# A change to a kernel

A Trainium2 kernel in Tile. Each change is traced through the code before it is run; then its result is given, and at the end why.

## The inputs

From the reference program:

~~~python
D_MODEL = 1024
BATCH = 1
SEQ = 1024
DEPTH = 1
GRID_W = 64
N_HEADS = 8
HEAD_DIM = 64
ATTN_WIDTH = N_HEADS * HEAD_DIM
CONV_WIDTH = D_MODEL // 2
CONV_K = 3
WIN_ROWS_MAX = 8
WIN_COLS = 16
Q_COL_BLOCK = 16
KEY_COL_SPAN = 32
D_FF = 4 * D_MODEL
EPS = 1e-6
NEG_INF = -1e30
PROJ_SPLITS = [ATTN_WIDTH, ATTN_WIDTH, ATTN_WIDTH, CONV_WIDTH, CONV_WIDTH, CONV_WIDTH, D_MODEL]
PROJ_WIDTH = 3 * ATTN_WIDTH + 3 * CONV_WIDTH + 2 * D_MODEL
kernel_name = "hybrid_natten2d_shortconv_gated_encoder"
_drawn_inputs = setup_inputs
def setup_inputs(seed: int = 0) -> dict:
    key = jax.random.key(seed)
    ks = jax.random.split(key, 16)
    f32 = jnp.float32
    def nrm(k, shape, scale):
        return jax.random.normal(k, shape, f32) * scale
    return {
        "x": nrm(ks[0], (BATCH, SEQ, D_MODEL), 1.0),
        "norm1_g": 1.0 + nrm(ks[1], (DEPTH, D_MODEL), 0.02),
        "w_in": nrm(ks[2], (DEPTH, D_MODEL, PROJ_WIDTH), D_MODEL ** -0.5),
        "q_norm_g": 1.0 + nrm(ks[3], (DEPTH, HEAD_DIM), 0.02),
        "k_norm_g": 1.0 + nrm(ks[4], (DEPTH, HEAD_DIM), 0.02),
        "rpb": nrm(ks[5], (DEPTH, N_HEADS, 2 * WIN_ROWS_MAX - 1, 2 * WIN_COLS - 1), 0.5),
        "conv_w": nrm(ks[6], (DEPTH, CONV_K, CONV_WIDTH), CONV_K ** -0.5),
        "w_attn_branch": nrm(ks[7], (DEPTH, ATTN_WIDTH, D_MODEL), ATTN_WIDTH ** -0.5),
        "w_conv_branch": nrm(ks[8], (DEPTH, CONV_WIDTH, D_MODEL), CONV_WIDTH ** -0.5),
        "w_o": nrm(ks[9], (DEPTH, D_MODEL, D_MODEL), D_MODEL ** -0.5),
        "norm2_g": 1.0 + nrm(ks[10], (DEPTH, D_MODEL), 0.02),
        "w_mlp_in": nrm(ks[11], (DEPTH, D_MODEL, D_FF), D_MODEL ** -0.5),
        "w_mlp_out": nrm(ks[12], (DEPTH, D_FF, D_MODEL), D_FF ** -0.5),
    }
def setup_inputs(seed=0):
    import zlib
    import numpy as np
    out = dict(_drawn_inputs(seed))
    spreads = {}
    factors = {'norm1_g': 2.842, 'q_norm_g': 22.906, 'k_norm_g': 28.354, 'norm2_g': 12.19, 'rpb': 34.065}
    for name, (base, spread) in spreads.items():
        noise = np.random.default_rng([zlib.crc32(name.encode()), seed]).standard_normal(out[name].shape)
        drawn = base * np.exp(spread * noise) if base else spread * noise
        out[name] = __import__('jax').numpy.asarray(drawn.astype(out[name].dtype))
    for name, factor in factors.items():
        out[name] = (out[name] * factor).astype(out[name].dtype)
    return out
~~~

## The kernel

This version passes the check below.

~~~python
from contextlib import ExitStack
from itertools import islice
import numpy as np
import concourse.bass as bass
import concourse.tile as tile
from concourse import mybir
from concourse.bass_isa import ReduceOp
from concourse._compat import with_exitstack
F32 = mybir.dt.float32
F16 = mybir.dt.float16
I32 = mybir.dt.int32
AF = mybir.ActivationFunctionType
OP = mybir.AluOpType
AX = mybir.AxisListType.X
D = 1024
S = 1024
H = 8
HD = 64
FF = 4096
EPS = 1e-6
NEG = -1e30
EXP = 0x7F800000
@with_exitstack
def encoder_block(ctx: ExitStack, tc: tile.TileContext, x, g1, w_in, gq, gk, rel, masks, conv_w,
                  w_a, w_b, w_o, g2, w_1, w_2, out):
    nc = tc.nc
    V, A, G, T, SP = nc.vector, nc.scalar, nc.gpsimd, nc.tensor, nc.sync
    base = ctx.enter_context(tc.tile_pool(name="base", bufs=1))
    rawp = ctx.enter_context(tc.tile_pool(name="rawp", bufs=5))
    wsp = ctx.enter_context(tc.tile_pool(name="wsp", bufs=2))
    psum = ctx.enter_context(tc.tile_pool(name="psum", bufs=2, space=bass.MemoryType.PSUM))
    ctx.enter_context(tc.manual_schedule())
    def bank(tag):
        return psum.tile([128, 512], F32, name="ps_" + tag, tag=tag)
    def bank16(tag):
        return psum.tile([128, 1024], F16, name="ps16_" + tag, tag=tag)
    ring, rc = ["d", "s", "o", "t"], [0]
    def anybank():
        rc[0] += 1
        return bank(ring[rc[0] % 4])
    sc = base.tile([128, 512], F32, name="sc")
    sci = sc.bitcast(I32)
    area = {"keep": [0, 0, 128], "prep": [128, 128, 224], "tmp": [224, 224, 512]}
    def cols_of(kind, n):
        a = area[kind]
        if a[1] + n > a[2]:
            assert kind != "keep"
            a[1] = a[0]
        a[1] += n
        return slice(a[1] - n, a[1])
    def keep(n=1):
        return cols_of("keep", n)
    def tmp(n=1):
        return cols_of("tmp", n)
    def at(c, i, n=1):
        return slice(c.start + i, c.start + i + n)
    def mul(a, b, out=None):
        out = out or tmp(a.stop - a.start)
        V.tensor_tensor(sc[:, out], sc[:, a], sc[:, b], op=OP.mult)
        return out
    def pow2(mx, top, s, inv, floor=True):
        if floor:
            V.tensor_scalar(sc[:, mx], sc[:, mx], 1e-30, None, op0=OP.max)
            yield
        V.tensor_scalar(sci[:, inv], sci[:, mx], EXP, None, op0=OP.bitwise_and)
        yield
        V.tensor_scalar(sci[:, s], sci[:, inv], -1.0, float((254 + top) << 23), op0=OP.mult, op1=OP.add)
        V.tensor_scalar(sci[:, inv], sci[:, inv], 1.0, float(-top * (1 << 23)), op0=OP.mult, op1=OP.add)
        yield
    fg, bg = [], []
    def advance(g):
        try:
            next(g)
            return True
        except StopIteration:
            return False
    def step(n=1):
        for _ in range(n):
            for g in list(fg):
                if not advance(g):
                    fg.remove(g)
    def tick(n=1):
        for _ in range(n):
            while bg and not advance(bg[0]):
                bg.pop(0)
    def drain():
        while fg:
            step()
    def flush():
        while bg:
            tick()
            step()
    late = []
    def unit(mms, post=None, steps=0, ticks=0):
        for ps, l, r, a, b in mms:
            T.matmul(ps, l, r, start=a, stop=b)
        settle()
        if post:
            late.append(post)
        for i in range(max(steps, ticks)):
            if i < steps:
                step()
            if i < ticks:
                tick()
    def settle():
        while late:
            late.pop(0)()
    wpool = {"ws": wsp}
    loads, loaded, done, vhome = [], [0], [0], []
    def load_upto(n):
        while loaded[0] < min(n, len(loads)):
            ch, p = loads[loaded[0]]
            loaded[0] += 1
            t = rawp.tile([128, 1024], F32, name="raw")
            k, w = ch.widths[p]
            for o, n1, src in ch.srcs[p]:
                SP.dma_start(t[:, :k * w].rearrange("p (k w) -> p k w", k=k)[:, :, o:o + n1], src)
            ch.raw.append(t)
    class Chunk:
        def __init__(self, srcs, widths, tag="ws", rows=None, half=None):
            self.srcs, self.tag, self.rows, self.widths = srcs, tag, rows, widths
            self.raw, self.ready, self.half = [], rows is None, half
        def prep(self):
            n = len(self.widths)
            nk = sum(k for k, _ in self.widths)
            rm, a, b, s = (cols_of("prep", i) for i in (nk, 1, 1, 1))
            self.inv = keep()
            o = 0
            for p, (k, w) in enumerate(self.widths):
                V.tensor_reduce(sc[:, at(rm, o, k)], self.raw[p][:, :k * w].rearrange("p (k w) -> p k w", k=k),
                                axis=AX, op=OP.max, apply_absolute_value=True)
                o += k
                yield
            if self.rows is not None:
                while not self.ready:
                    yield
                mul(rm, self.rows, rm)
                yield
            V.tensor_reduce(sc[:, a], sc[:, rm], axis=AX, op=OP.max)
            G.partition_all_reduce(sc[:, b], sc[:, a], 128, ReduceOp.max)
            yield
            yield from pow2(b, 14, s, self.inv)
            if self.rows is not None:
                V.tensor_scalar(sc[:, rm], sc[:, self.rows], sc[:, s], None, op0=OP.mult)
                yield
            tot = sum(k * w for k, w in self.widths)
            if self.half is not None:
                if not self.half:
                    vhome.append(wsp.tile([128, 2, 2, tot], F16, name="w16_v", tag="ws"))
                self.parts = vhome[0][:, self.half]
            else:
                self.parts = wpool[self.tag].tile([128, 2, tot], F16, name="w16_" + self.tag, tag=self.tag)
            f = o = 0
            todo = []
            for p, (k, w) in enumerate(self.widths):
                if self.rows is None:
                    todo.append((p, [(0, k * w, s.start)], f))
                else:
                    todo.append((p, [(i * w, w, rm.start + o + i) for i in range(k)], f))
                f += k * w
                o += k
            prev = None
            for it in todo + [None]:
                if prev:
                    p, parts, f = prev
                    for o, m, c in parts:
                        V.scalar_tensor_tensor(self.parts[:, 1, f + o:f + o + m], self.raw[p][:, o:o + m],
                                               sc[:, c:c + 1], self.parts[:, 0, f + o:f + o + m],
                                               op0=OP.mult, op1=OP.subtract)
                    done[0] += 1
                    load_upto(done[0] + 5)
                if it:
                    p, parts, f = it
                    for o, m, c in parts:
                        A.activation(self.parts[:, 0, f + o:f + o + m], self.raw[p][:, o:o + m], AF.Copy,
                                     scale=sc[:, c:c + 1])
                prev = it
                yield
    def push(*chunks):
        for ch in chunks:
            bg.append(ch.prep())
    def tiles_of(w):
        return w.rearrange("(k p) c -> p k c", p=128)
    win, wo, wa, wb, w1, w2 = (tiles_of(w) for w in (w_in, w_o, w_a, w_b, w_1, w_2))
    def cols(w, cs, kp=2):
        srcs = []
        for p in range(8 // kp):
            o, l = 0, []
            for c, n in cs:
                l.append((o, n, w[:, kp * p:kp * p + kp, c:c + n]))
                o += n
            srcs.append(l)
        return srcs, [(kp, sum(n for _, n in cs))] * (8 // kp)
    rowsA, rowsB, rowsM = keep(4), keep(4), keep(8)
    rowsH = [keep(4) for _ in range(8)]
    cV = [Chunk(*cols(win, [(1024 + 256 * j, 256)], 4), half=j) for j in range(2)]
    cQ, cK = (Chunk(*cols(win, [(c, 512)])) for c in (0, 512))
    cConv = [Chunk(*cols(win, [(2048 + 128 * j, 128), (2560 + 128 * j, 128), (1536 + 128 * j, 128)]))
             for j in range(4)]
    cG = [Chunk(*cols(win, [(3072 + 256 * j, 256), (4096 + 256 * j, 256)])) for j in range(4)]
    cA = [Chunk([[(0, 256, wa[:, :, 256 * j:256 * j + 256])]], [(4, 256)], "wa", rowsA) for j in range(4)]
    cB = [Chunk([[(0, 256, wb[:, :, 256 * j:256 * j + 256])]], [(4, 256)], "wb", rowsB) for j in range(4)]
    cO = [Chunk(*cols(wo, [(512 * j, 512)]), rows=rowsM) for j in range(2)]
    c1 = [Chunk(*cols(w1, [(512 * j, 512)])) for j in range(8)]
    c2 = [Chunk([[(0, 1024, w2[:, 4 * j + k:4 * j + k + 1, :])] for k in range(4)], [(1, 1024)] * 4,
                rows=rowsH[j]) for j in range(8)]
    order = cV + [cQ, cK] + cConv
    for j in range(4):
        order += [cG[j], cA[j], cB[j]]
    order += cO + [c1[0], c1[1], c2[0]]
    for j in range(2, 8):
        order += [c1[j], c2[j - 1]]
    order += [c2[7]]
    for ch in order:
        for p in range(len(ch.widths)):
            loads.append((ch, p))
    pqk, pln = ExitStack(), ExitStack()
    wqk = pqk.enter_context(tc.tile_pool(name="pqk", bufs=2, side="right"))
    w1p = pln.enter_context(tc.tile_pool(name="pln", bufs=2, side="right"))
    xt = {}
    def load_x(b):
        xt[b] = w1p.tile([128, D], F32, name="xt", bufs=3)
        SP.dma_start(xt[b], x[b * 128:(b + 1) * 128, :])
    def bcast(dst, src, n):
        SP.dma_start(dst, bass.AP(tensor=src.tensor, offset=src.offset, ap=[[0, 128], [1, n]]))
    gt = w1p.tile([128, D], F32, name="gt", bufs=1)
    gqk = base.tile([128, 2, HD], F32, name="gqk")
    cw = base.tile([128, 4, 3], F32, name="cw")
    mk = base.tile([128, 2, 384], F32, name="mk")
    load_x(0)
    bcast(gt, g1, D)
    load_upto(2)
    load_x(1)
    load_upto(4)
    load_x(2)
    bcast(gqk[:, 0], gq, HD)
    bcast(gqk[:, 1], gk, HD)
    load_upto(5)
    SP.dma_start(cw, conv_w)
    SP.dma_start(mk, masks)
    idi = base.tile([128, 128], I32, name="idi")
    ident = base.tile([128, 128], F16, name="ident")
    G.iota(idi, pattern=[[1, 128]], base=0, channel_multiplier=-1)
    V.tensor_scalar(ident, idi, 0.0, None, op0=OP.is_equal)
    UT = base.tile([128, 2, 8, S], F16, name="uT", tag="U")
    QD = base.tile([128, 4, 2, 2, S], F16, name="qD", tag="Q")
    KD = base.tile([128, 8, S], F16, name="kD", tag="K")
    VT = base.tile([128, 8, 2, 512], F16, name="vT", tag="V")
    def gain(g, top, s, inv):
        m = tmp()
        V.tensor_reduce(sc[:, m], g, axis=AX, op=OP.max, apply_absolute_value=True)
        yield
        V.tensor_scalar(sc[:, m], sc[:, m], 2.0 ** -20, None, op0=OP.max)
        yield
        yield from pow2(m, top, s, inv, floor=False)
    def rstd(ss, n, y):
        k = ss.stop - ss.start
        v, q = tmp(k), tmp(k)
        V.tensor_scalar(sc[:, v], sc[:, ss], 1.0 / n, EPS, op0=OP.mult, op1=OP.add)
        A.activation(sc[:, q], sc[:, v], AF.Sqrt)
        yield
        V.reciprocal(sc[:, y], sc[:, q])
        yield
        V.scalar_tensor_tensor(sc[:, q], sc[:, y], -0.5, sc[:, y], op0=OP.mult, op1=OP.mult)
        yield
        mul(q, v, q)
        yield
        V.scalar_tensor_tensor(sc[:, y], sc[:, q], 1.5, sc[:, y], op0=OP.add, op1=OP.mult)
        yield
    def ln_vec(pool, xin, g, s, res, eng):
        us = pool.tile([128, D], F32, name="us")
        ss, y = tmp(), tmp()
        A.activation(us, xin, AF.Square, accum_out=sc[:, ss])
        yield
        yield from rstd(ss, D, y)
        mul(y, s, y)
        yield
        V.scalar_tensor_tensor(us, xin, sc[:, y], g, op0=OP.mult, op1=OP.mult)
        u16 = pool.tile([128, 2, D], F16, name="u16")
        A.activation(u16[:, 0], us, AF.Copy)
        yield
        eng.tensor_tensor(u16[:, 1], us, u16[:, 0], op=OP.subtract)
        res.append(u16)
    def ln_trans(u16, b, dst):
        for s in range(2):
            pt = bank16("t")
            for k in range(8):
                T.transpose(pt[:, k * 128:(k + 1) * 128], u16[:, s, k * 128:(k + 1) * 128], ident)
            o = dst[:, s, :, b * 128:(b + 1) * 128]
            i = pt.rearrange("p (k t) -> p k t", k=8)
            if s == 0:
                A.activation(o, i, AF.Copy)
            else:
                V.tensor_copy(o, i)
    PASSES = ((0, 0), (0, 1), (1, 0))
    def group(ps, pairs):
        return [(ps, l, r, i == 0, i == len(pairs) - 1) for i, (l, r) in enumerate(pairs)]
    def tok_mms(ps, act, b, ch, nk, w, c, n=512):
        return group(ps, [(act(sa, k)[:, b * 128:(b + 1) * 128], ch.parts[:, sw, k * w + c:k * w + c + n])
                          for k in range(nk) for sa, sw in PASSES])
    def ch_mms(ps, act, half, ch, nk, w, c):
        return group(ps, [(ch.parts[:, sw, k * w + c:k * w + c + 128], act(sa, k)[:, half * 512:half * 512 + 512])
                          for k in range(nk) for sw, sa in PASSES])
    actU = lambda s, k: UT[:, s, k]
    su, isu = keep(), keep()
    sgq, isgq, sgk, isgk = (keep() for _ in range(4))
    u16 = [[] for _ in range(8)]
    fg.append(gain(gt, 9, su, isu))
    fg.append(ln_vec(w1p, xt[0], gt, su, u16[0], G))
    step(5)
    push(cV[0])
    while fg:
        step(1)
        tick(1)
    fg.append(ln_vec(w1p, xt[1], gt, su, u16[1], G))
    ln_trans(u16[0][0], 0, UT)
    while bg:
        tick()
        step()
    drain()
    load_x(3)
    push(cV[1])
    fg.append(gain(gqk[:, 0], 11, sgq, isgq))
    fg.append(gain(gqk[:, 1], 11, sgk, isgk))
    def v_unit(b, j, steps, ticks):
        ps = bank("ds"[j])
        def post():
            hi, lo = (VT[:, b, s, 256 * j:256 * j + 256] for s in range(2))
            A.activation(hi, ps[:, :256], AF.Copy, scale=2.0 ** -20)
            V.scalar_tensor_tensor(lo, ps[:, :256], 2.0 ** -20, hi, op0=OP.mult, op1=OP.subtract)
        unit(tok_mms(ps[:, :256], actU, b, cV[j], 8, 256, 0, 256), post, steps, ticks)
    for b in range(8):
        if b + 2 < 8:
            fg.append(ln_vec(w1p, xt[b + 2], gt, su, u16[b + 2], G))
        v_unit(b, 0, 5, 4)
        if b == 1:
            flush()
            push(cQ)
            v_unit(0, 1, 2, 1)
        if b + 1 < 8:
            while not u16[b + 1]:
                step()
            ln_trans(u16[b + 1][0], b + 1, UT)
        if b >= 1:
            v_unit(b, 1, 5, 2)
        if b + 4 < 8:
            load_x(b + 4)
    drain()
    flush()
    pln.close()
    base2 = ctx.enter_context(tc.tile_pool(name="base2", bufs=1))
    BT = base2.tile([128, 2, 4, S], F16, name="bT", tag="B")
    pbias = ExitStack()
    wbias = pbias.enter_context(tc.tile_pool(name="pbias", bufs=2))
    cpos, cneg, cinv = keep(), keep(), keep()
    mul(isgq, isgk, cpos)
    mul(sgq, sgk, cinv)
    V.tensor_scalar(sc[:, cneg], sc[:, cpos], -0.125, None, op0=OP.mult)
    V.tensor_scalar(sc[:, cpos], sc[:, cpos], 0.125, None, op0=OP.mult)
    V.tensor_scalar(sc[:, cinv], sc[:, cinv], 8.0, None, op0=OP.mult)
    def bias_load(p):
        t = wbias.tile([128, 2, 3, 128], F32, name="bias")
        for r in range(16):
            o = (15 - r) * 8
            SP.dma_start(t[8 * r:8 * r + 8], rel[:, 2 * p:2 * p + 2, :, o:o + 128])
        m = wbias.tile([128, 2, 384], F32, name="biasm")
        return t, m
    def bias_make(t, m, e):
        te = t[:, e].rearrange("p b k -> p (b k)")
        V.scalar_tensor_tensor(te, te, sc[:, cinv], mk[:, 0], op0=OP.mult, op1=OP.add)
        G.tensor_tensor(m[:, e], te, mk[:, 1], op=OP.add)
    bias = {0: bias_load(0)}
    def qk_vec(ps, inv, g, sg, kind, res):
        qs = wqk.tile([128, 512], F32, name="qs", bufs=2)
        sq = wqk.tile([128, 512], F32, name="sq", bufs=1)
        A.activation(qs, ps, AF.Copy, scale=sc[:, inv])
        A.activation(sq, qs, AF.Square)
        yield
        ss, y = tmp(8), tmp(8)
        V.tensor_reduce(sc[:, ss], sq.rearrange("p (h d) -> p h d", h=8), axis=AX, op=OP.add)
        yield
        yield from rstd(ss, HD, y)
        V.tensor_scalar(sc[:, y], sc[:, y], sc[:, sg], None, op0=OP.mult)
        yield
        q3 = qs.rearrange("p (h d) -> p h d", h=8)
        V.tensor_tensor(q3, q3, sc[:, y][:, :, None].to_broadcast([128, 8, HD]), op=OP.mult)
        yield
        V.tensor_tensor(q3, q3, g[:, None, :].to_broadcast([128, 8, HD]), op=OP.mult)
        if kind == "q":
            t = wqk.tile([128, 2, 8, HD], F16, name="q16")
            hi, lo = t[:, 0], t[:, 1]
        else:
            t = wqk.tile([128, 8, 2, HD], F16, name="k16")
            hi, lo = t[:, :, 0], t[:, :, 1]
        A.activation(hi, q3, AF.Copy)
        yield
        V.tensor_tensor(lo, q3, hi, op=OP.subtract)
        res.append(t)
    def q_trans(t, b):
        pt = bank16("t")
        p4 = pt.rearrange("p (a s t) -> p a s t", a=4, s=2)
        for a in range(4):
            for s in range(2):
                T.transpose(p4[:, a, s], t[:, s, 2 * a:2 * a + 2].rearrange("p h d -> p (h d)"), ident)
        tok = slice(b * 128, (b + 1) * 128)
        def post():
            A.activation(QD[0:64, :, 0, :, tok], p4[0:64], AF.Copy)
            V.tensor_copy(QD[64:128, :, 1, :, tok], p4[64:128])
        late.append(post)
    def k_trans(t, b):
        pt = bank16("t")
        for h in range(8):
            T.transpose(pt[:, h * 128:(h + 1) * 128], t[:, h].rearrange("p s d -> p (s d)"), ident)
        late.append(lambda: A.activation(KD[:, :, b * 128:(b + 1) * 128],
                                         pt.rearrange("p (h t) -> p h t", h=8), AF.Copy))
    def dup():
        for a in range(4):
            A.dma_start(QD[64:128, a, 0], QD[0:64, a, 0])
            A.dma_start(QD[0:64, a, 1], QD[64:128, a, 1])
    q16 = {}
    todo = [("q", b) for b in range(8)] + [("k", b) for b in range(8)]
    def finish_qk(n):
        kind, b = todo[n]
        while not q16[n]:
            step()
        (q_trans if kind == "q" else k_trans)(q16.pop(n)[0], b)
    iqk = {}
    for n, (kind, b) in enumerate(todo):
        ch = cQ if kind == "q" else cK
        if b == 0:
            iqk[kind] = mul(isu, ch.inv, keep())
            push(cK if kind == "q" else cConv[0])
        ps = bank("do"[n % 2])
        q16[n] = []
        def post(ps=ps, kind=kind, n=n):
            fg.append(qk_vec(ps, iqk[kind], gqk[:, 0 if kind == "q" else 1], sgq if kind == "q" else sgk,
                             kind, q16[n]))
        unit(tok_mms(ps, actU, b, ch, 8, 512, 0), post, 6, 3)
        if n >= 3:
            finish_qk(n - 3)
        if n == 11:
            dup()
        if n in (5, 6):
            bias_make(*bias[0], n - 5)
        if b == 7:
            flush()
    settle()
    conv_ready = {}
    def conv_start(j):
        ch = cConv[j]
        ch.iv = mul(isu, ch.inv, keep())
        ch.cwj = cols_of("prep", 3)
        V.tensor_scalar(sc[:, ch.cwj], cw[:, j], sc[:, ch.iv], None, op0=OP.mult)
    conv_start(0)
    first = [bank("o"), bank("o")]
    for half in range(2):
        unit(ch_mms(first[half], actU, half, cConv[0], 8, 384, 0), None, 8, 0)
        finish_qk(13 + half)
    while not q16[15]:
        step()
    settle()
    finish_qk(15)
    settle()
    drain()
    pqk.close()
    p2 = ExitStack()
    w2p = p2.enter_context(tc.tile_pool(name="p2", bufs=2))
    def perm(t, half=None):
        v = t.rearrange("p (r b c) -> p b r c", r=16, b=8)
        return v if half is None else v[:, 4 * half:4 * half + 4]
    def conv_post(j, g, half, ps, d):
        ch = cConv[j]
        p3 = ps.rearrange("p (b r c) -> p b r c", b=4, r=16)
        if g == 0:
            if half == 0:
                d["z"] = w2p.tile([128, S + 2], F32, name="z", bufs=1)
                G.memset(d["z"][:, 0:1], 0.0)
                G.memset(d["z"][:, S + 1:S + 2], 0.0)
            A.activation(perm(d["z"][:, 1:S + 1], half), p3, AF.Copy, scale=sc[:, ch.iv])
            return
        if g == 1:
            zn = perm(d["z"][:, 1:S + 1], half)
            V.tensor_tensor(zn, p3, zn, op=OP.mult)
            if half == 1:
                yield
                z, c = d["z"], ch.cwj
                cv = d["cv"] = w2p.tile([128, S], F32, name="cv", bufs=1)
                A.activation(cv, z[:, 0:S], AF.Copy, scale=sc[:, at(c, 0)])
                yield
                V.scalar_tensor_tensor(cv, z[:, 1:S + 1], sc[:, at(c, 1)], cv, op0=OP.mult, op1=OP.add)
                yield
                V.scalar_tensor_tensor(cv, z[:, 2:S + 2], sc[:, at(c, 2)], cv, op0=OP.mult, op1=OP.add)
                yield
            return
        cv = d["cv"]
        V.tensor_tensor(perm(cv, half), p3, perm(cv, half), op=OP.mult)
        if half == 1:
            conv_tail.append(conv_split(j, cv))
    def conv_split(j, cv):
        ch = cConv[j]
        m, s, inv = tmp(), tmp(), tmp()
        V.tensor_reduce(sc[:, m], cv, axis=AX, op=OP.max, apply_absolute_value=True)
        yield
        yield from pow2(m, 14, s, inv)
        mul(inv, ch.iv, at(rowsB, j))
        V.tensor_scalar(cv, cv, sc[:, s], None, op0=OP.mult)
        yield
        bh, bl = (BT[:, w, j].rearrange("p (b r c) -> p b r c", b=8, r=16) for w in range(2))
        A.activation(bh, perm(cv), AF.Copy)
        yield
        V.tensor_tensor(bl, perm(cv), bh, op=OP.subtract)
    def conv_mms(j, skip=None):
        d = {}
        for g in range(3):
            for half in range(2):
                if skip and g == 0:
                    ps = skip[half]
                else:
                    ps = bank("d")
                    yield from ch_mms(ps, actU, half, cConv[j], 8, 384, 128 * g)
                conv_q.append(conv_post(j, g, half, ps, d))
    conv_q, conv_live, conv_tail = [], [], []
    def conv_step(n):
        for _ in range(n):
            while conv_live and not advance(conv_live[0]):
                conv_live.pop(0)
            if conv_tail and not advance(conv_tail[0]):
                conv_tail.pop(0)
    steps = [(p, i, e) for p in range(4) for i in range(8) for e in range(2)]
    N = len(steps)
    st, obank = {}, {}
    def rng(i):
        lo, hi = max(i - 1, 0), min(i + 1, 7)
        return lo, hi - lo + 1
    def at_qk(s):
        p, i, e = steps[s]
        lo, nb = rng(i)
        ps = bank("s")
        for w in range(2):
            T.matmul(ps[:, :nb * 128], QD[:, p, e, w, i * 128:(i + 1) * 128],
                     KD[:, 2 * p + e, lo * 128:(lo + nb) * 128], start=w == 0, stop=w == 1)
        st[s] = {"ps": ps, "n": nb * 128}
    def at_max(s):
        p, i, e = steps[s]
        d = st[s]
        t, m = bias[p]
        if 0 < i < 7:
            bm = m[:, e]
        else:
            bm = (t[:, e, 1:3] if i == 0 else t[:, e, 0:2]).rearrange("p b k -> p (b k)")
        z = d["z"] = w2p.tile([128, 384], F32, name="sz", bufs=4)
        d["mx"] = tmp()
        V.tensor_tensor_reduce(z[:, :d["n"]], d["ps"][:, :d["n"]], bm, 1.0, -3.0e38, OP.add, OP.max,
                               accum_out=sc[:, d["mx"]])
    def at_exp(s):
        d = st[s]
        nm = tmp()
        d["sm"] = tmp()
        V.tensor_scalar(sc[:, nm], sc[:, d["mx"]], sc[:, cneg], None, op0=OP.mult)
        z = d["z"][:, :d["n"]]
        A.activation(z, z, AF.Exp, scale=sc[:, cpos], bias=sc[:, nm], accum_out=sc[:, d["sm"]])
    def at_recip(s):
        d = st[s]
        d["r"] = tmp()
        V.reciprocal(sc[:, d["r"]], sc[:, d["sm"]])
    def at_hi(s):
        d = st[s]
        n = d["n"]
        V.tensor_scalar(sc[:, d["r"]], sc[:, d["r"]], 2.0 ** 14, None, op0=OP.mult)
        d["P"] = w2p.tile([128, 2, 384], F16, name="P16", bufs=3)
        A.activation(d["P"][:, 0, :n], d["z"][:, :n], AF.Copy, scale=sc[:, d["r"]])
    def at_lo(s):
        d = st[s]
        n, P = d["n"], d["P"]
        V.scalar_tensor_tensor(P[:, 1, :n], d["z"][:, :n], sc[:, d["r"]], P[:, 0, :n],
                               op0=OP.mult, op1=OP.subtract)
    def at_trans(s):
        d = st[s]
        nb = d["n"] // 128
        pt = d["pt"] = bank16("t")
        for w in range(2):
            for k in range(nb):
                o = (w * nb + k) * 128
                T.transpose(pt[:, o:o + 128], d["P"][:, w, k * 128:(k + 1) * 128], ident)
    def at_evac(s):
        d = st[s]
        nb = d["n"] // 128
        PT = d["PT"] = w2p.tile([128, 2, 3, 128], F16, name="PT", bufs=4)
        A.activation(PT[:, :, :nb].rearrange("p s k t -> p s (k t)"),
                     d["pt"][:, :2 * nb * 128].rearrange("p (s k) -> p s k", s=2), AF.Copy)
    def at_pv(s):
        p, i, _ = steps[s]
        lo, nb = rng(i)
        if i % 4 == 0:
            obank[p] = bank("o")
        O = obank[p]
        seq = [(k, sp, sv) for k in range(nb) for sp, sv in PASSES]
        for n, (k, sp, sv) in enumerate(seq):
            for e in range(2):
                hd = (2 * p + e) * HD
                T.matmul(O[64 * e:64 * e + 64, (i % 4) * 128:(i % 4 + 1) * 128],
                         VT[:, lo + k, sv, hd:hd + HD], st[s + e]["PT"][:, sp, k],
                         start=n == 0, stop=n == len(seq) - 1)
        for e in range(2):
            del st[s + e]
    def at_out(s):
        p, i, _ = steps[s]
        if i % 4 == 3:
            O = obank[p]
            half = slice((i // 4) * 512, (i // 4 + 1) * 512)
            hi, lo_ = QD[:, p, 0, 0, half], QD[:, p, 0, 1, half]
            A.activation(hi, O, AF.Copy, scale=2.0 ** -14)
            V.scalar_tensor_tensor(lo_, O, 2.0 ** -14, hi, op0=OP.mult, op1=OP.subtract)
    conv = conv_mms(0, first)
    PER = {0: 6}
    def emit(g, n):
        for ps, l, r, a, b in islice(g, n):
            T.matmul(ps, l, r, start=a, stop=b)
    for k in range(N + 9):
        p, w = min(k // 16, 3), k % 16
        if k < N and w == 0:
            if p:
                emit(conv, 1000)
                flush()
                conv_start(p)
                conv = conv_mms(p)
            push(cConv[p + 1] if p < 3 else cG[0])
        if k < N and p < 3 and w == 3:
            bias[p + 1] = bias_load(p + 1)
        if k < N and p < 3 and w in (9, 11):
            bias_make(*bias[p + 1], (w - 9) // 2)
        ok = lambda d: 0 <= k - d < N
        if ok(0):
            at_qk(k)
        emit(conv, PER.get(p, 9) // 2 + 1)
        if ok(2):
            at_recip(k - 2)
        if ok(3):
            at_lo(k - 3)
        if ok(5):
            at_evac(k - 5)
        if ok(2):
            at_hi(k - 2)
        if ok(1):
            at_max(k - 1)
        conv_step(1)
        conv_live.extend(conv_q)
        conv_q.clear()
        tick(1)
        if ok(1):
            at_exp(k - 1)
        tick(1)
        if ok(4):
            at_trans(k - 4)
        emit(conv, PER.get(p, 9) // 2)
        if k % 2 == 1 and ok(7):
            at_pv(k - 7)
        if k % 2 == 0 and ok(8):
            at_out(k - 8)
    emit(conv, 1000)
    conv_live.extend(conv_q)
    while conv_live or conv_tail:
        conv_step(1)
    flush()
    for k in range(4):
        V.tensor_scalar(sc[:, at(rowsA, k)], sc[:, cV[k // 2].inv], sc[:, isu], 2.0 ** 20, op0=OP.mult, op1=OP.mult)
    for ch in cA + cB:
        ch.ready = True
    p2.close()
    pbias.close()
    p3 = ExitStack()
    wpool["wa"] = wpool["wb"] = p3.enter_context(tc.tile_pool(name="wab", bufs=2))
    w3p = p3.enter_context(tc.tile_pool(name="p3", bufs=2))
    M = (base.tile([128, 8, S], F16, name="mH", tag="K"), base.tile([128, 8, S], F16, name="mL", tag="V"))
    push(cA[0], cB[0])
    actA = lambda s, k: QD[:, k, 0, s]
    actB = lambda s, k: BT[:, s, k]
    invG = {}
    def m_split(n, m, s):
        A.activation(M[0][:, n], m, AF.Copy, scale=sc[:, s])
        yield
        V.scalar_tensor_tensor(M[1][:, n], m, sc[:, s], M[0][:, n], op0=OP.mult, op1=OP.subtract)
    def m_done(n, m):
        mx, s = tmp(), tmp()
        V.tensor_reduce(sc[:, mx], m, axis=AX, op=OP.max, apply_absolute_value=True)
        yield
        yield from pow2(mx, 14, s, at(rowsM, n))
        yield from m_split(n, m, s)
    def gate_units(n, sg, post):
        j, cc = n // 2, (n % 2) * 128
        for g in range(2):
            for half in range(2):
                ps = anybank()
                def fin(ps=ps, g=g, half=half):
                    t = sg[g, half] = w3p.tile([128, 512], F32, name=f"sg{g}")
                    A.activation(t, ps, AF.Sigmoid, scale=sc[:, invG[j]])
                    post(g, half, t)
                unit(ch_mms(ps, actU, half, cG[j], 8, 512, 256 * g + cc), fin, 3, 3)
    def branch_units(n, post):
        j, cc = n // 2, (n % 2) * 128
        for g, act, ch in ((0, actA, cA[j]), (1, actB, cB[j])):
            for half in range(2):
                ps = anybank()
                unit(ch_mms(ps, act, half, ch, 4, 256, cc),
                     lambda ps=ps, g=g, half=half, ch=ch: post(g, half, ps, sc[:, ch.inv]), 2, 1)
    for n in range(8):
        j = n // 2
        if n % 2 == 0:
            if n:
                flush()
            invG[j] = mul(isu, cG[j].inv, keep())
        if n % 2 == 0 and 0 < n < 6 or n == 1:
            push(cG[j + 1], cA[j + 1], cB[j + 1])
        sg, y, mt = {}, {}, []
        def add(half, t, sg=sg, mt=mt):
            if not mt:
                mt.append(w3p.tile([128, S], F32, name="m", bufs=1))
            m = mt[0]
            V.tensor_tensor(m[:, half * 512:half * 512 + 512], sg[0, half], t, op=OP.add)
        if n < 7:
            gate_units(n, sg, lambda g, half, t: None)
            if n == 0:
                flush()
            def post(g, half, ps, iv, sg=sg, add=add):
                t = sg[g, half]
                V.scalar_tensor_tensor(t, ps, iv, t, op0=OP.mult, op1=OP.mult)
                if g == 1:
                    add(half, t)
            branch_units(n, post)
            late.append(lambda n=n, mt=mt: fg.append(m_done(n, mt[0])))
        else:
            flush()
            push(cO[0])
            tick(4)
            def post(g, half, ps, iv, y=y):
                y[g, half] = w3p.tile([128, 512], F32, name=f"y{g}")
                A.activation(y[g, half], ps, AF.Copy, scale=iv)
            branch_units(n, post)
            X1 = base.tile([128, 8, D], F32, name="x1", tag="Q")
            for b in range(8):
                SP.dma_start(X1[:, b], x[b * 128:(b + 1) * 128, :])
            settle()
            drain()
            s7 = tmp()
            def bound():
                mm, m2, mx = tmp(4), tmp(2), tmp()
                for g in range(2):
                    for half in range(2):
                        V.tensor_reduce(sc[:, at(mm, 2 * half + g)], y[g, half], axis=AX, op=OP.max,
                                        apply_absolute_value=True)
                yield
                V.tensor_tensor(sc[:, m2], sc[:, mm.start:mm.start + 4:2], sc[:, mm.start + 1:mm.start + 4:2],
                                op=OP.add)
                V.tensor_reduce(sc[:, mx], sc[:, m2], axis=AX, op=OP.max)
                yield from pow2(mx, 14, s7, at(rowsM, 7))
                for ch in cO:
                    ch.ready = True
            fg.append(bound())
            def post7(g, half, t, add=add):
                V.tensor_tensor(t, t, y[g, half], op=OP.mult)
                if g == 1:
                    add(half, t)
            gate_units(n, sg, post7)
            settle()
            fg.append(m_split(n, mt[0], s7))
    drain()
    flush()
    p3.close()
    p4 = ExitStack()
    w4p = p4.enter_context(tc.tile_pool(name="p4", bufs=2))
    g2t = w4p.tile([128, D], F32, name="g2t", bufs=1)
    bcast(g2t, g2, D)
    su2, isu2 = keep(), keep()
    fg.append(gain(g2t, 9, su2, isu2))
    U2 = base.tile([128, 2, 8, S], F16, name="u2T", tag="U")
    actM = lambda s, k: M[s][:, k]
    actU2 = lambda s, k: U2[:, s, k]
    push(cO[1])
    v16 = [[] for _ in range(8)]
    def proj(b, half, post=None):
        ps = anybank()
        def fin():
            o = X1[:, b, 512 * half:512 * half + 512]
            V.scalar_tensor_tensor(o, ps, sc[:, cO[half].inv], o, op0=OP.mult, op1=OP.add)
            if half:
                fg.append(ln_vec(w4p, X1[:, b], g2t, su2, v16[b], V))
        unit(tok_mms(ps, actM, b, cO[half], 8, 512, 0), fin, 6, 3)
    def trans2(b):
        while not v16[b]:
            step()
        ln_trans(v16[b][0], b, U2)
    for b in range(8):
        proj(b, 0)
    flush()
    push(c1[0])
    for b in range(8):
        proj(b, 1)
        if b >= 3:
            trans2(b - 3)
    flush()
    settle()
    Ht = {}
    def h_done(c, n, hh, r, mx, cc):
        s, inv, s2 = tmp(), tmp(), tmp()
        V.tensor_tensor(sc[:, at(mx, 0)], sc[:, at(mx, 0)], sc[:, at(mx, 1)], op=OP.max)
        yield
        yield from pow2(at(mx, 0), 6, s, inv)
        A.activation(hh[:, 0, n], r, AF.Square, scale=sc[:, s])
        mul(s, s, s2)
        mul(cc, inv, inv)
        yield
        mul(inv, inv, at(rowsH[c], n))
        V.scalar_tensor_tensor(r, r, sc[:, s2], r, op0=OP.mult, op1=OP.mult)
        yield
        V.tensor_tensor(hh[:, 1, n], r, hh[:, 0, n], op=OP.subtract)
    def mlp_in(c):
        ch = c1[c]
        cc = mul(isu2, ch.inv, keep())
        hh = (base if c % 3 < 2 else base2).tile([128, 2, 4, S], F16, name="hT", tag=("K", "V", "B")[c % 3])
        Ht[c] = hh
        for q in range(2):
            ns = (2 * q, 2 * q + 1)
            r = {}
            mx = {n: tmp(2) for n in ns}
            for half in range(2):
                for n in ns:
                    ps = anybank()
                    def post(n=n, half=half, ps=ps, r=r, mx=mx):
                        if not half:
                            r[n] = w4p.tile([128, S], F32, name="r", bufs=4)
                        V.tensor_scalar(r[n][:, half * 512:half * 512 + 512], ps, 0.0, None, op0=OP.max, op1=OP.max,
                                        accum_out=sc[:, at(mx[n], half)])
                        if half:
                            fg.append(h_done(c, n, hh, r[n], mx[n], cc))
                    unit(ch_mms(ps, actU2, half, ch, 8, 512, 128 * n), post, 5, 3)
                    if c == 0 and q == 0 and half == 0:
                        trans2(5 + n)
                        if n == 1:
                            trans2(7)
    def mlp_out(c, last=False):
        ch = c2[c]
        hh = Ht.pop(c)
        actH = lambda s, k: hh[:, s, k]
        for b in range(8):
            for half in range(2):
                ps = anybank()
                def post(b=b, half=half, ps=ps):
                    o = X1[:, b, half * 512:half * 512 + 512]
                    V.scalar_tensor_tensor(o, ps, sc[:, ch.inv], o, op0=OP.mult, op1=OP.add)
                    if last:
                        SP.dma_start(out[b * 128:(b + 1) * 128, half * 512:half * 512 + 512], o)
                unit(tok_mms(ps, actH, b, ch, 4, 1024, 512 * half), post, 2, 2)
    def finished(c):
        settle()
        drain()
        c2[c].ready = True
    push(c1[1])
    mlp_in(0)
    flush()
    for c in range(1, 8):
        finished(c - 1)
        push(c2[c - 1])
        mlp_in(c)
        flush()
        if c == 7:
            finished(7)
        push(c1[c + 1] if c < 7 else c2[7])
        mlp_out(c - 1)
        flush()
    mlp_out(7, True)
    settle()
    p4.close()
def _masks():
    r = np.arange(16)[:, None, None, None, None]
    c = np.arange(8)[None, :, None, None, None]
    bb = np.arange(3)[None, None, :, None, None]
    kr = np.arange(16)[None, None, None, :, None]
    kc = np.arange(8)[None, None, None, None, :]
    start = np.clip(r - 4, 0, 8)
    row = (kr >= start) & (kr < start + 8)
    rel = 8 * bb + kc - c
    colm = (rel >= 0) & (rel <= 15)
    full = (16, 8, 3, 16, 8)
    row, colm = (np.broadcast_to(a, full).reshape(128, 384) for a in (row, colm))
    return np.stack([np.where(a, 0.0, NEG) for a in (row, colm)], 1).astype(np.float32)
def kernel(x, norm1_g, w_in, q_norm_g, k_norm_g, rpb, conv_w, w_attn_branch, w_conv_branch, w_o,
           norm2_g, w_mlp_in, w_mlp_out):
    import concourse.bacc as bacc
    from concourse.bass_utils import run_bass_kernel_spmd
    a = {k: np.asarray(v) for k, v in dict(
        x=x, g1=norm1_g, w_in=w_in, gq=q_norm_g, gk=k_norm_g, conv_w=conv_w, w_a=w_attn_branch,
        w_b=w_conv_branch, w_o=w_o, g2=norm2_g, w_1=w_mlp_in, w_2=w_mlp_out).items()}
    x0 = a["x"][0]
    arrays = {"x": x0.reshape(16, 8, 8, D).transpose(1, 0, 2, 3).reshape(S, D)}
    for k in ("g1", "w_in", "gq", "gk"):
        arrays[k] = a[k][0]
    pad = np.zeros((H, 31, 31), np.float32)
    pad[:, 8:23] = np.asarray(rpb)[0]
    rel = np.empty((8, H, 3, 31, 8), np.float32)
    for c in range(8):
        for bb in range(3):
            o = 8 * bb - c + 7
            rel[c, :, bb] = pad[:, :, o:o + 8]
    arrays["rel"] = rel.reshape(8, H, 3, 248)
    arrays["masks"] = _masks()
    arrays["conv_w"] = a["conv_w"][0].reshape(3, 4, 128).transpose(2, 1, 0)
    for k in ("w_a", "w_b", "w_o", "g2", "w_1", "w_2"):
        arrays[k] = a[k][0]
    arrays = {"in_" + k: np.ascontiguousarray(v) for k, v in arrays.items()}
    nc = bacc.Bacc("TRN2", target_bir_lowering=False, num_devices=1)
    args = [nc.dram_tensor(k, v.shape, mybir.dt.from_np(v.dtype), kind="ExternalInput").ap()
            for k, v in arrays.items()]
    args.append(nc.dram_tensor("out_y", (S, D), F32, kind="ExternalOutput").ap())
    with tile.TileContext(nc) as tc:
        encoder_block(tc, *args)
    r = run_bass_kernel_spmd(nc, [arrays], core_ids=[0])
    y = r.results[0]["out_y"].reshape(8, 16, 8, D).transpose(1, 0, 2, 3)
    return np.ascontiguousarray(y).reshape(1, S, D)
~~~

## The check

Each version is built for the chip and then run in the instruction-level simulator with its race detector on. The run must end, and the outputs must be finite and agree with the reference within bounds. A version can fail by a data race, a semaphore race, a deadlock, NaN or inf, wrong values, a read of memory that it has not written, or a refusal by the build. The simulator fills memory that was never written with NaN and refuses most reads of bytes that still belong to an earlier tile. Tile gives a tile its slot at its first write; tiles of one tag take their slots in the order in which the code first writes them, while other ready work may be reordered; a deadlock over slots is found when the kernel is built. The race detector takes semaphore waits and drains, with what follows from them, as order. Queue order serves between TensorE's matmuls and transposes, except in the row-tile case below; on another engine it does not order a compute instruction's write after an earlier compute instruction's read, whatever the distance. It also counts as data races, when nothing orders them, two engines on one PSUM bank and 32-partition quadrant, reads included; two matmuls from different row tiles of one tiling mode into one bank and quadrant; and two Pool instructions in which different Q7 cores both read or both write the same 16 partitions, the cores being counted from each operand's start partition. A wait on an engine's compute instruction covers its earlier compute instructions. Most reads of SBUF or PSUM bytes last written under another tensor's name are refused, padding included.

## Change 1, to the kernel above

~~~diff
--- before.py
+++ after.py
@@ -20,9 +20,24 @@
 EPS = 1e-6
 NEG = -1e30
 EXP = 0x7F800000
+def plan():
+    def block(w, groups, per=2, tiles=8, first=0):
+        return [(w, first + k, per, groups) for k in range(0, tiles, per)]
+    p = [(("V", j), block("w_in", [(1024 + 256 * j, 256)], 4)) for j in range(2)]
+    p += [(("Q", 0), block("w_in", [(0, 512)])), (("K", 0), block("w_in", [(512, 512)]))]
+    p += [(("C", j), block("w_in", [(c + 128 * j, 128) for c in (2048, 2560, 1536)])) for j in range(4)]
+    for j in range(4):
+        p.append((("G", j), block("w_in", [(3072 + 256 * j, 256), (4096 + 256 * j, 256)])))
+        p += [((k, j), block(w, [(256 * j, 256)], 4, 4)) for k, w in (("A", "w_a"), ("B", "w_b"))]
+    p += [(("O", j), block("w_o", [(512 * j, 512)])) for j in range(2)]
+    for j in range(9):
+        if j < 8:
+            p.append((("1", j), block("w_1", [(512 * j, 512)])))
+        if j > 0:
+            p.append((("2", j - 1), block("w_2", [(0, 1024)], 1, 4, 4 * (j - 1))))
+    return p
 @with_exitstack
-def encoder_block(ctx: ExitStack, tc: tile.TileContext, x, g1, w_in, gq, gk, rel, masks, conv_w,
-                  w_a, w_b, w_o, g2, w_1, w_2, out):
+def encoder_block(ctx: ExitStack, tc: tile.TileContext, x, weights, g1, gq, gk, rel, masks, conv_w, g2, out):
     nc = tc.nc
     V, A, G, T, SP = nc.vector, nc.scalar, nc.gpsimd, nc.tensor, nc.sync
     base = ctx.enter_context(tc.tile_pool(name="base", bufs=1))
@@ -109,16 +124,15 @@
     loads, loaded, done, vhome = [], [0], [0], []
     def load_upto(n):
         while loaded[0] < min(n, len(loads)):
-            ch, p = loads[loaded[0]]
+            ch, p, o = loads[loaded[0]]
             loaded[0] += 1
             t = rawp.tile([128, 1024], F32, name="raw")
-            k, w = ch.widths[p]
-            for o, n1, src in ch.srcs[p]:
-                SP.dma_start(t[:, :k * w].rearrange("p (k w) -> p k w", k=k)[:, :, o:o + n1], src)
+            m = ch.widths[p][0] * ch.widths[p][1]
+            SP.dma_start(t[:, :m], bass.AP(tensor=weights.tensor, offset=weights.offset + o, ap=[[m, 128], [1, m]]))
             ch.raw.append(t)
     class Chunk:
-        def __init__(self, srcs, widths, tag="ws", rows=None, half=None):
-            self.srcs, self.tag, self.rows, self.widths = srcs, tag, rows, widths
+        def __init__(self, widths, tag="ws", rows=None, half=None):
+            self.tag, self.rows, self.widths = tag, rows, widths
             self.raw, self.ready, self.half = [], rows is None, half
         def prep(self):
             n = len(self.widths)
@@ -179,41 +193,21 @@
     def push(*chunks):
         for ch in chunks:
             bg.append(ch.prep())
-    def tiles_of(w):
-        return w.rearrange("(k p) c -> p k c", p=128)
-    win, wo, wa, wb, w1, w2 = (tiles_of(w) for w in (w_in, w_o, w_a, w_b, w_1, w_2))
-    def cols(w, cs, kp=2):
-        srcs = []
-        for p in range(8 // kp):
-            o, l = 0, []
-            for c, n in cs:
-                l.append((o, n, w[:, kp * p:kp * p + kp, c:c + n]))
-                o += n
-            srcs.append(l)
-        return srcs, [(kp, sum(n for _, n in cs))] * (8 // kp)
     rowsA, rowsB, rowsM = keep(4), keep(4), keep(8)
     rowsH = [keep(4) for _ in range(8)]
-    cV = [Chunk(*cols(win, [(1024 + 256 * j, 256)], 4), half=j) for j in range(2)]
-    cQ, cK = (Chunk(*cols(win, [(c, 512)])) for c in (0, 512))
-    cConv = [Chunk(*cols(win, [(2048 + 128 * j, 128), (2560 + 128 * j, 128), (1536 + 128 * j, 128)]))
-             for j in range(4)]
-    cG = [Chunk(*cols(win, [(3072 + 256 * j, 256), (4096 + 256 * j, 256)])) for j in range(4)]
-    cA = [Chunk([[(0, 256, wa[:, :, 256 * j:256 * j + 256])]], [(4, 256)], "wa", rowsA) for j in range(4)]
-    cB = [Chunk([[(0, 256, wb[:, :, 256 * j:256 * j + 256])]], [(4, 256)], "wb", rowsB) for j in range(4)]
-    cO = [Chunk(*cols(wo, [(512 * j, 512)]), rows=rowsM) for j in range(2)]
-    c1 = [Chunk(*cols(w1, [(512 * j, 512)])) for j in range(8)]
-    c2 = [Chunk([[(0, 1024, w2[:, 4 * j + k:4 * j + k + 1, :])] for k in range(4)], [(1, 1024)] * 4,
-                rows=rowsH[j]) for j in range(8)]
-    order = cV + [cQ, cK] + cConv
-    for j in range(4):
-        order += [cG[j], cA[j], cB[j]]
-    order += cO + [c1[0], c1[1], c2[0]]
-    for j in range(2, 8):
-        order += [c1[j], c2[j - 1]]
-    order += [c2[7]]
-    for ch in order:
-        for p in range(len(ch.widths)):
-            loads.append((ch, p))
+    rows = {"A": lambda j: rowsA, "B": lambda j: rowsB, "O": lambda j: rowsM, "2": lambda j: rowsH[j]}
+    chunks, offset = {}, 0
+    for (kind, j), pieces in plan():
+        ch = chunks[kind, j] = Chunk([(nk, sum(n for _, n in cs)) for _, _, nk, cs in pieces],
+                                     {"A": "wa", "B": "wb"}.get(kind, "ws"),
+                                     rows[kind](j) if kind in rows else None, j if kind == "V" else None)
+        for p, (k, w) in enumerate(ch.widths):
+            loads.append((ch, p, offset))
+            offset += 128 * k * w
+    cV, cConv, cG, cA, cB, cO, c1, c2 = ([chunks[k, j] for j in range(n)] for k, n in
+                                         (("V", 2), ("C", 4), ("G", 4), ("A", 4), ("B", 4), ("O", 2), ("1", 8),
+                                          ("2", 8)))
+    cQ, cK = chunks["Q", 0], chunks["K", 0]
     pqk, pln = ExitStack(), ExitStack()
     wqk = pqk.enter_context(tc.tile_pool(name="pqk", bufs=2, side="right"))
     w1p = pln.enter_context(tc.tile_pool(name="pln", bufs=2, side="right"))
@@ -415,8 +409,8 @@
                                          pt.rearrange("p (h t) -> p h t", h=8), AF.Copy))
     def dup():
         for a in range(4):
-            A.dma_start(QD[64:128, a, 0], QD[0:64, a, 0])
-            A.dma_start(QD[0:64, a, 1], QD[64:128, a, 1])
+            SP.dma_start(QD[64:128, a, 0], QD[0:64, a, 0])
+            SP.dma_start(QD[0:64, a, 1], QD[64:128, a, 1])
     q16 = {}
     todo = [("q", b) for b in range(8)] + [("k", b) for b in range(8)]
     def finish_qk(n):
@@ -892,7 +886,10 @@
         w_b=w_conv_branch, w_o=w_o, g2=norm2_g, w_1=w_mlp_in, w_2=w_mlp_out).items()}
     x0 = a["x"][0]
     arrays = {"x": x0.reshape(16, 8, 8, D).transpose(1, 0, 2, 3).reshape(S, D)}
-    for k in ("g1", "w_in", "gq", "gk"):
+    arrays["weights"] = np.concatenate([
+        np.concatenate([a[w][0][128 * k0:128 * (k0 + nk), c:c + n].reshape(nk, 128, n) for c, n in cs], 2)
+        .transpose(1, 0, 2).reshape(-1) for _, pieces in plan() for w, k0, nk, cs in pieces])
+    for k in ("g1", "gq", "gk", "g2"):
         arrays[k] = a[k][0]
     pad = np.zeros((H, 31, 31), np.float32)
     pad[:, 8:23] = np.asarray(rpb)[0]
@@ -904,15 +901,13 @@
     arrays["rel"] = rel.reshape(8, H, 3, 248)
     arrays["masks"] = _masks()
     arrays["conv_w"] = a["conv_w"][0].reshape(3, 4, 128).transpose(2, 1, 0)
-    for k in ("w_a", "w_b", "w_o", "g2", "w_1", "w_2"):
-        arrays[k] = a[k][0]
     arrays = {"in_" + k: np.ascontiguousarray(v) for k, v in arrays.items()}
     nc = bacc.Bacc("TRN2", target_bir_lowering=False, num_devices=1)
-    args = [nc.dram_tensor(k, v.shape, mybir.dt.from_np(v.dtype), kind="ExternalInput").ap()
-            for k, v in arrays.items()]
-    args.append(nc.dram_tensor("out_y", (S, D), F32, kind="ExternalOutput").ap())
+    args = {k[3:]: nc.dram_tensor(k, v.shape, mybir.dt.from_np(v.dtype), kind="ExternalInput").ap()
+            for k, v in arrays.items()}
+    args["out"] = nc.dram_tensor("out_y", (S, D), F32, kind="ExternalOutput").ap()
     with tile.TileContext(nc) as tc:
-        encoder_block(tc, *args)
+        encoder_block(tc, **args)
     r = run_bass_kernel_spmd(nc, [arrays], core_ids=[0])
     y = r.results[0]["out_y"].reshape(8, 16, 8, D).transpose(1, 0, 2, 3)
     return np.ascontiguousarray(y).reshape(1, S, D)
~~~

### Trace

1. The hunks in order.
- New `plan()`: a list of `((kind, j), pieces)`, each piece being `(w, k0, nk, groups)`.
- The signature of `encoder_block` loses six weight arguments and gains `weights`.
- `load_upto`: one DMA per raw piece, from the flat DRAM tensor at element offset `o`, into `t[:, :m]` (pool `rawp`, 5 bufs).
- `Chunk.__init__` drops `srcs`.
- The chunk lists and `loads` are now built from `plan()`.
- `dup()`: eight DMAs on QD move from the ACT queue to the SP queue.
- Host: `arrays["weights"]` is packed, and `g2` joins the plain copies.
- Host: arguments are passed by keyword.
No PSUM bank, pool size or scalar column changes.

2. Does the load order still match? `load_upto` walks `loads` in list order, and `prep` reads `self.raw[p]`, so the order must follow the pushes. The old order was V0 V1 Q K C0..C3, then G A B four times, O0 O1, 1_0 1_1 2_0, 1_2 2_1, and so on to 1_7 2_6, then 2_7. In `plan()` the last loop gives:
- j=0: only ("1",0).
- j=1: ("1",1), ("2",0).
- j=2: ("1",2), ("2",1).
- j=7: ("1",7), ("2",6).
- j=8: only ("2",7).
The two orders are identical, so the look-ahead of 5 meets the same chunks at the same counts.

3. Do the widths agree?
- V: per=4, tiles=8 gives k=0,4, widths [(4,256)]*2, as before.
- Q and K: four pieces of (2,512).
- C: groups of three 128s give (2,384), four pieces, in column order 2048, 2560, 1536.
- G: (2,512), four pieces.
- A and B: `block(w, ..., 4, 4)` gives range(0,4,4), one piece (4,256).
- O and 1: (2,512), four pieces.
- 2: `block("w_2", [(0, 1024)], 1, 4, 4 * (j - 1))` gives four pieces (1,1024) with k0 = 4*(j-1)+k. For the chunk numbered j-1 that is the old `4 * j + k`.
All of these equal the old values.

4. Are the constructor positions right? The call passes widths, tag, rows, half. The tag is "wa" or "wb" for A and B, else "ws". Rows come from `rows[kind](j)` only for A, B, O and 2; the lambda takes `j` as a parameter, so `rowsH[j]` is not a late-bound loop variable. `half` is 0 or 1 for V and None elsewhere, and `if self.half is not None` reads half 0 correctly. `vhome` is filled when V0 is prepared first. The generator unpacks eight lists into eight names with sizes 2,4,4,4,4,2,8,8, and `cQ, cK` follow. The `keep` calls stay in their order, so the scalar columns do not move.

5. Does the packed layout match the read? For a C piece with k0=2: rows 256..511 reshape to (2,128,128), joining three groups on axis 2 gives (2,128,384), and the transpose gives (128,2,384). The flat element of partition p, tile k, column c is p*768 + k*384 + c. The DMA reads `ap=[[m, 128], [1, m]]` with m = 2*384 = 768 into `t[:, :m]`, so `t[p, k*384+c]` receives w_in[(2+k)*128+p, ...]. The old rearranged destination placed the same value there. For w_2, m = 1024 and one tile gives p*1024 + c. A and B have nk=4, n=256, position p*1024 + k*256 + c. All agree.

6. Do the offsets agree? The device adds `128 * k * w` per piece in plan order. The host emits nk*128*sum(n) elements per piece in the same nested order. First trips: V0 pieces at 0 and 131072, V1 at 262144. C0 follows V (4 × 131072) and Q, K (8 × 131072), so it starts at 1572864, and its second piece is 98304 further. The last piece is 131072 long and ends at the total: w_in 5242880 + A and B 1048576 + w_o 1048576 + w_1 and w_2 8388608 = 15728640. The last read is offset + 127*1024 + 1023, the last element. Nothing leaves the tensor.

7. Is every byte read in a raw slot written? `prep` reads `self.raw[p][:, :k * w]`, and the conversions read `o:o+m` inside the same k*w. The one DMA writes exactly k*w columns. Columns 768..1023 of a C tile stay unwritten and unread. The DMA is f32 to f32 with no cast, on SP, with a contiguous last dimension; 128 partitions give 128 runs of up to 4 KiB, far below the 65,535-descriptor limit the Trainium skill gives for DMAs issued from SP.

8. Do removed names survive anywhere? `tiles_of`, `win`, `wo`, `wa`, `wb`, `w1`, `w2`, `cols`, `order`, `srcs`: later text uses `w1p`, `wab` as a pool name and `cols_of`, none of them these. The outer scope now assigns `k`, `w`, `p`, `ch`, `offset`; the nested functions bind their own `k`, `w` and `ch`, except the lambda `ok`, whose `k` the main loop sets before each call, so no closure picks up a value changed here. `push(*chunks)` shadows `chunks` only inside itself.

9. Keyword arguments: `k[3:]` strips "in_", giving x, weights, g1, gq, gk, g2, rel, masks, conv_w, plus out. The signature asks for exactly these. The wrapper's body is not printed; forwarding keywords is the ordinary form, and no printed line contradicts it. `g2` is the 1-D row that `bcast(g2t, g2, D)` expects. `weights` is 1-D like `g1`, and its access pattern is built as `bcast` builds its own.

10. Can `dup()` on SP hang? It runs at n=11. `finish_qk(7)` at n=10 put the last q evacuation in `late`, and `settle()` inside the unit of n=11 emitted it. So all QD writers precede the copies in emission order. SP now holds later raw loads behind these waits. Could an evacuation need a load queued behind `dup`? The q evacuations need transposes of q16, matmuls on cQ and UT, and gqk, all loaded earlier. ACT and DVE work interleaved before n=11 includes the cK and cConv[0] preparation, whose raw pieces were loaded by `load_upto(done[0] + 5)` in earlier text. Each raw slot wait refers to a piece whose last reader was emitted just before `done[0] += 1`. Every wait points backwards, so no cycle forms.

11. Does SP lose an ordering that ACT gave? The first copy reads QD[0:64,a,0] and writes QD[64:128,a,0]; the second reads QD[64:128,a,1] and writes QD[0:64,a,1]. The four ranges are disjoint, so the Trainium skill's warning that DMAs on one queue are not ordered does no harm. The sources were written by ACT (0:64) and VectorE (64:128). The ACT-written source now needs a cross-engine wait, which Tile derives from tile accesses. `at_qk` reads all 128 partitions and waits on the copies' completion. `at_out` overwrites QD[:, p, 0] much later, after the matmuls that had to wait for the same copies. SP may start a DMA and copy plainly; neither transpose nor cast is involved.

12. Weighing: layout, offsets, order and widths match piece by piece, and the scheduling change only points backwards. The riskiest new access is the flat read at `weights.offset + o`, closed by `offset += 128 * k * w` against the host's `.transpose(1, 0, 2).reshape(-1)` in the same `plan()`. Second is `dup()` on SP, closed by `settle()` in the unit of n=11. The remaining doubt is the unprinted wrapper and Tile's allotment of DMA semaphores. The forecast is a pass.

Verdict before the run: it passes the check (chance of passing: 93 in 100).

### Result

The version passed the check.

## Why change 1 passed

A near version deadlocked:

~~~text
DeadlockException: Deadlock detected!
Tile raw_93 (needed by I-94, InstDMACopy from kernel.py::131) is waiting for a slot of tag 'raw' (without tag= or offset=, a tile's tag is its name) of pool 'rawp' (bufs=5); all of that tag's slots are held by raw_83, raw_85, raw_87, raw_89, raw_91.
If the tiles on a line above must be live at the same time, raise bufs= for their tag or give some of them another tag.
  line 909, in kernel: with tile.TileContext(nc) as tc:
~~~

From that version to this one:

~~~diff
--- before.py
+++ after.py
@@ -128,6 +128,6 @@
             loaded[0] += 1
             t = rawp.tile([128, 1024], F32, name="raw")
-            n = ch.widths[p][0] * ch.widths[p][1]
-            SP.dma_start(t[:, :n], bass.AP(tensor=weights.tensor, offset=weights.offset + o, ap=[[n, 128], [1, n]]))
+            m = ch.widths[p][0] * ch.widths[p][1]
+            SP.dma_start(t[:, :m], bass.AP(tensor=weights.tensor, offset=weights.offset + o, ap=[[m, 128], [1, m]]))
             ch.raw.append(t)
     class Chunk:
~~~

The easiest place to break was the loop bound in `load_upto(n)`. Its test, `while loaded[0] < min(n, len(loads))`, reads `n` again on every trip. This version stores the row length as `m = ch.widths[p][0] * ch.widths[p][1]`, so `n` stays the caller's limit. The limits are 2, 4 and 5 at the start and `done[0] + 5` after each conversion. The sixth load is therefore written only after the first piece's readers and `done[0] += 1`, and five slots suffice.

The near version wrote `n = ch.widths[p][0] * ch.widths[p][1]`. The first V piece makes that 4 × 256 = 1024, above the 124 entries of `loads`. Later pieces give 1024 or 768, so the first call, `load_upto(2)`, would try to issue every load. No raw tile has a written reader by then. The message fits: `raw_93` waits while five tiles, `raw_83` to `raw_91`, hold all slots of tag `raw`. The message names the slots. The rebinding follows from the code and is the only difference between the versions. Within the code, the deciding rule is that a local name in the loop body must not replace the bound. The packed reads are sound because host and device both walk `plan()` with 128 × k × w elements per piece.

The trace in hindsight. The forecast was right. Steps 2, 5 and 6 carry it: the order, the layout and the offsets recount correctly, with C0 at 1572864 and 15728640 elements in all. One gap remains: step 8 looked for name clashes in the outer scope and in nested functions, but never asked whether the new local in `load_upto` disturbs that function's own `n`. Step 10 used `load_upto(done[0] + 5)` as the limit without closing this. Step 9 rested on the unprinted wrapper. The pass settles in the simulator the keyword call, the `dup()` move to SP and the semaphore doubt of step 12. It settles none of them for the chip.

To carry over. When a loader loop's body is rewritten with a new local name, check that the name is not the bound that the `while` test reads again. Then confirm that, under `manual_schedule`, no load beyond the pool's slot count is issued before the last reader of the oldest tile is written if that reader waits, directly or through other work, for something behind that load on its engine.
